# Two transformer layers: three gated mixers, cross attention, gated feed-forward, layer norms

A Trainium2 kernel in Tile, and a series of changes to it. Each change is traced through the code, then its result is given.

`make_program` lists weight chunks and matmul steps; the step loop emits each step's matmuls into one of 8 PSUM banks and runs the step's `POST` function one step later. Each weight chunk is loaded as a raw tile on `nc.sync`, then split into a rounded `whi` and a remainder `wlo`, so that three matmuls per product keep nearly full precision. `refill` splits chunks ahead of their use, up to `pairs` live chunks, and most large tiles share the 37 slots of tag `a4`. Attention, rope, recurrence and norm work is written as generators that `advance` moves by one stage per call, and `need` marks hold a step back until its operands have been issued. Cross-engine waits follow from the tracked tile accesses, and a tile's slot is free again after its last accessor.

## The inputs

The reference program's inputs, by name, type and shape:

~~~text
x: float32 [1, 512, 1024]
mem: float32 [1, 256, 1024]
w_in: float32 [2, 1024, 8192]
lam_qk: float32 [2, 4, 64]
diff_subln: float32 [2, 128]
conv_w: float32 [2, 4, 1024]
conv_b: float32 [2, 1024]
gate_w: float32 [2, 2, 16, 64, 64]
gate_b: float32 [2, 2, 1024]
lru_lambda: float32 [2, 1024]
w_br_a: float32 [2, 512, 1024]
w_br_b: float32 [2, 1024, 1024]
w_br_c: float32 [2, 512, 1024]
w_out: float32 [2, 1024, 1024]
ln1_g: float32 [2, 1024]
ln1_b: float32 [2, 1024]
xq: float32 [2, 1024, 1024]
xkv: float32 [2, 1024, 2048]
xo: float32 [2, 1024, 1024]
ln2_g: float32 [2, 1024]
ln2_b: float32 [2, 1024]
w_up: float32 [2, 1024, 5632]
w_down: float32 [2, 2816, 1024]
ln3_g: float32 [2, 1024]
ln3_b: float32 [2, 1024]
~~~

## The kernel

This version passes the check below.

~~~python
import math
from contextlib import ExitStack
import numpy as np
import concourse.bass as bass
import concourse.tile as tile
from concourse import mybir
from concourse.masks import make_identity
from concourse._compat import with_exitstack
F32 = mybir.dt.float32
F32R = mybir.dt.float32r
AF = mybir.ActivationFunctionType
ALU = mybir.AluOpType
AX = mybir.AxisListType
P = 128
D = 1024
S = 512
L = 2
MEM = 256
HID = 2816
NT = S // P
KT = D // P
ALPHA = (2 * L) ** 0.25
LN_EPS = 1e-5
COEF = 0.5 / ALPHA
EPS_LN = LN_EPS / (ALPHA * ALPHA)
GROUPS = ((0, 12), (12, 10))
OFF_AQ, OFF_AK, OFF_AV, OFF_RX, OFF_RG, OFF_CQ, OFF_CK, OFF_CV, OFF_GL = (
    0, 512, 1024, 1536, 2560, 3584, 4096, 4608, 5120)
NEG = -1.0e30
NCOLS = 65
class Step:
    def __init__(self, kind, chunks, **kw):
        self.kind = kind
        self.chunks = chunks
        self.act = None
        self.post = None
        self.pre = None
        self.need = ()
        self.pairs = 3
        self.__dict__.update(kw)
def make_program():
    chunks, steps = [], []
    def ch(name, l, k0, nk, c0, nc_):
        chunks.append((name, l, k0, nk, c0, nc_))
        return len(chunks) - 1
    def tile_step(name, l, c0, act, post, n0=0, n1=S, **kw):
        c = ch(name, l, 0, KT, c0, P)
        st = Step("a", [c], act=act, post=post, nk=KT, ncol=P, off=0, n0=n0, n1=n1, **kw)
        steps.append(st)
        return st
    def group(name, l, k0, nk, c0, act, post, pairs, tokens=NT, needs=None, pre=None):
        cs = [ch(name, l, k0 + 2 * k, 2, c0, 512) for k in range(nk // 2)]
        for t in range(tokens):
            st = Step("b", cs, act=act, post=post + (t,), t=t, pairs=pairs)
            if needs:
                st.need = tuple(n.format(t=t) for n in needs)
            if pre and t == 0:
                st.pre = pre
            steps.append(st)
    for l in range(L):
        def a_heads(h0, h1):
            for h in range(h0, h1):
                tile_step("w_in", l, OFF_AQ + P * h, "x", ("rope", l, "A", h, 0), pairs=6)
                tile_step("w_in", l, OFF_AK + P * h, "x", ("rope", l, "A", h, 1), pairs=6)
        if l == 0:
            a_heads(0, 2)
            group("w_in", l, 0, KT, OFF_AV, "x", ("v", l, "A"), 6)
            a_heads(2, 4)
        else:
            group("w_in", l, 0, KT, OFF_AV, "x", ("v", l, "A"), 6,
                  needs=("x%d_3_{t}" % (l - 1),))
            a_heads(0, 4)
        def c_pair(u):
            tile_step("w_in", l, OFF_CQ + P * u, "x", ("rope", l, "C", u, 0))
            tile_step("w_in", l, OFF_CK + P * u, "x", ("rope", l, "C", u, 1))
        def gates(br, *ns):
            for n in ns:
                tile_step("w_in", l, OFF_GL + {"A": 0, "B": D, "C": 2 * D}[br] + P * n, "x",
                          ("gate", l, br, n))
        def project(br, n):
            c = ch({"A": "w_br_a", "C": "w_br_c"}[br], l, 0, 4, P * n, 2 * P)
            for m in (0, 1):
                steps.append(Step("a", [c], act="o" + br, post=("merge", l, br, n + m), nk=4,
                                  ncol=2 * P, off=P * m, n0=0, n1=S, need=("o%s%d" % (br, l),)))
        group("w_in", l, 0, KT, OFF_CV, "x", ("v", l, "C"), 6)
        gates("A", *range(KT))
        c_pair(0)
        gates("C", 0)
        c_pair(1)
        project("A", 0)
        project("A", 2)
        c_pair(2)
        project("A", 4)
        project("A", 6)
        c_pair(3)
        for n in range(KT):
            st = tile_step("w_in", l, OFF_RX + P * n, "x", ("rx", l, n))
            if n == 0:
                st.pre = ("gw", l)
            tile_step("w_in", l, OFF_RG + P * n, "x", ("rg", l, n))
            if n < KT - 1:
                gates("C", n + 1)
            if n in (3, 4, 5, 7):
                project("C", {3: 0, 4: 2, 5: 4, 7: 6}[n])
        for n in range(KT):
            tile_step("w_in", l, OFF_GL + D + P * n, "x", ("gate", l, "B", n))
        for n in range(KT):
            tile_step("w_br_b", l, P * n, "oB", ("merge", l, "B", n), need=("oB%d" % l,),
                      pre=("mem", l) if n == 5 else None)
        for kt in range(2):
            tile_step("xkv", l, P * kt, "mem", ("memk", l, kt), n0=0, n1=MEM, pairs=5)
        for h in range(2):
            group("w_out", l, 0, KT, 512 * h, "m", ("ln", l, 1, h), 5,
                  needs=("m%d" % l,))
        for kt in range(2, KT):
            tile_step("xkv", l, P * kt, "mem", ("memk", l, kt), n0=0, n1=MEM, pairs=5)
        group("xkv", l, 0, KT, D, "mem", ("memv", l, 0), 6, tokens=2)
        for kt in range(KT):
            tile_step("xq", l, P * kt, "x", ("xq", l, kt), pairs=4,
                      need=tuple("x%d_1_%d" % (l, t) for t in range(NT)))
        group("xkv", l, 0, KT, D + 512, "mem", ("memv", l, 1), 5, tokens=2)
        for h in range(2):
            group("xo", l, 0, KT, 512 * h, "ox", ("ln", l, 2, h), 6,
                  needs=("ox%d_{t}" % l,))
        for gi, (j0, nj) in enumerate(GROUPS):
            if gi == 0:
                cs = [ch("w_up", l, 0, KT, HID * (i % 2) + P * (i // 2), P) for i in range(4)]
                for hf in range(2):
                    for i in range(4):
                        steps.append(Step(
                            "a", [cs[i]], act="x", nk=KT, ncol=P, off=0,
                            n0=256 * hf, n1=256 * hf + 256, bank="up%d" % i,
                            post=("up", l, i // 2, i % 2) if hf else None, pairs=6,
                            need=("x%d_2_%d" % (l, 2 * hf), "x%d_2_%d" % (l, 2 * hf + 1))))
            for j in range(j0 + (2 if gi == 0 else 0), j0 + nj):
                tile_step("w_up", l, P * j, "x", ("up", l, j, 0), pairs=6)
                tile_step("w_up", l, HID + P * j, "x", ("up", l, j, 1), pairs=6)
            for h in range(2):
                group("w_down", l, j0, nj, 512 * h, "h",
                      ("ln", l, 3, h) if gi else ("acc", l, h), 7)
    return chunks, steps
@with_exitstack
def kernel_body(
    ctx: ExitStack,
    tc: tile.TileContext,
    x_in: bass.AP,
    xT_in: bass.AP,
    memT_in: bass.AP,
    wts: bass.AP,
    cols_in: bass.AP,
    gw_in: bass.AP,
    lam_in: bass.AP,
    lnp_in: bass.AP,
    tabs_in: bass.AP,
    out: bass.AP,
):
    nc = tc.nc
    chunks, steps = make_program()
    NCH = len(chunks)
    cp = ctx.enter_context(tc.tile_pool(name="cp", bufs=1))
    big = ctx.enter_context(tc.tile_pool(name="big", bufs=1))
    psp = ctx.enter_context(tc.tile_pool(name="psp", bufs=1, space=bass.MemoryType.PSUM))
    ctx.enter_context(tc.manual_schedule())
    count = [0]
    def nm(s):
        count[0] += 1
        return "%s_%d" % (s, count[0])
    def a4(s, shape, dt=F32):
        return big.tile([P] + shape, dt, tag="a4", name=nm(s), bufs=37)
    def t2(s, width=S):
        return big.tile([P, width], F32, tag="t2", name=nm(s), bufs=16)
    def t2r(s):
        return big.tile([P, S], F32R, tag="t2", name=nm(s), bufs=16)
    def small(s):
        return big.tile([P, 16], F32, tag="sm", name=nm(s), bufs=24)
    def bank(s="ps"):
        return psp.tile([P, 512], F32, tag="bank", name=nm(s), bufs=8)
    def f(ap):
        return ap.bitcast(F32)
    V, A, G, T = nc.vector, nc.scalar, nc.gpsimd, nc.tensor
    def const(s, shape):
        return cp.tile([P] + shape, F32, tag=s, name=s)
    x_res = [const("x%d" % t, [D]) for t in range(NT)]
    tabs = const("tabs", [4, S])
    ropeC, ropeS, maskA, maskC = (tabs[:, i, :] for i in range(4))
    ident = const("ident", [P])
    cols = const("cols", [L, NCOLS])
    hb = const("hb", [L, 16])
    sp4 = const("sp4", [L, KT])
    nsp4 = const("nsp4", [L, KT])
    gain = const("gain", [L])
    neglam = const("neglam", [L])
    expo = const("expo", [1])
    def conv_w(l, k, n):
        return cols[:, l, k * 8 + n:k * 8 + n + 1]
    def conv_b(l, n):
        return cols[:, l, 32 + n:33 + n]
    last_use = [0] * NCH
    first_use = [None] * NCH
    for s, st in enumerate(steps):
        for c in st.chunks:
            last_use[c] = s
            if first_use[c] is None:
                first_use[c] = s
    raws, hi, lo, late = {}, {}, {}, []
    ptr = {"raw": 0, "split": 0}
    RAW_AHEAD = 3
    def load_raw():
        c = ptr["raw"]
        if c >= NCH:
            return
        raws[c] = a4("raw", [1024])
        nc.sync.dma_start(raws[c], wts[c])
        ptr["raw"] += 1
    def split_chunk(s):
        c = ptr["split"]
        while ptr["raw"] <= c:
            load_raw()
        h, lw, raw = a4("whi", [1024], F32R), a4("wlo", [1024], F32R), raws.pop(c)
        A.copy(h, raw)
        hi[c], lo[c] = h, lw
        late.append((lw, raw, h, G if chunks[c][0] == "xkv" and chunks[c][4] < D else V))
        ptr["split"] += 1
    def flush():
        for lw, raw, h, eng in late:
            eng.tensor_tensor(lw, raw, f(h), ALU.subtract)
        late.clear()
        while ptr["raw"] < min(NCH, ptr["split"] + RAW_AHEAD):
            load_raw()
    def refill(s, pairs, limit):
        n = 0
        while ptr["split"] < NCH and n < limit:
            done = sum(1 for c in hi if last_use[c] <= s)
            if len(hi) - done >= pairs:
                break
            split_chunk(min(s, len(steps) - 1))
            n += 1
        for c in [c for c in hi if last_use[c] <= s]:
            del hi[c], lo[c]
    acts = {}
    done = {}
    active, queue, fresh, arriving = [], [], [], []
    def mark(k):
        done[k] = done.get(k, 0) + 1
    goals = {}
    for l in range(L):
        goals["oA%d" % l] = goals["oC%d" % l] = 16
        goals["oB%d" % l] = KT
        goals["m%d" % l] = KT
        for t in range(NT):
            goals["ox%d_%d" % (l, t)] = 4
    def met(k):
        return done.get(k, 0) >= goals.get(k, 1)
    def step_side(g):
        try:
            next(g)
            return True
        except StopIteration:
            return False
    def advance():
        for g in list(active):
            if not step_side(g):
                active.remove(g)
        for _ in range({"x": 2, "y": 4}.get(queue[0][0], 1) if queue else 0):
            if queue:
                g = queue.pop(0)[1]
                if step_side(g):
                    active.append(g)
        active.extend(fresh)
        fresh.clear()
        queue.extend(arriving)
        arriving.clear()
    def new_act(name, n):
        acts[name] = [(a4(name + "h", [2, S], F32R), a4(name + "l", [2, S], F32R))
                      for _ in range((n + 1) // 2)]
        return acts[name]
    def act_of(name, kt):
        h, lw = acts[name][kt // 2]
        return h[:, kt % 2, :], lw[:, kt % 2, :]
    def scores(sc, qk, c, i, w):
        qh, ql, kk = qk
        r = slice(64 * c, 64 * c + 64)
        T.matmul(sc[:, :w], qh[:, c, i * P:(i + 1) * P], kk[:, c, :w], start=True, stop=False)
        T.matmul(sc[:, :w], ql[r, i * P:(i + 1) * P], kk[r, c, :w], start=False, stop=True)
    def attn_a(l, h, i, qk):
        w = (i + 1) * P
        st = small("st")
        pr = [t2("pr"), t2("pr")]
        for c in range(2):
            sc = bank("sc")
            scores(sc, qk, c, i, w)
            V.tensor_tensor_reduce(pr[c][:, :w], sc[:, :w], maskA[:, (3 - i) * P:], -0.125, -NEG,
                                   ALU.add, ALU.min, st[:, c:c + 1])
        for c in range(2):
            A.activation(pr[c][:, :w], pr[c][:, :w], AF.Exp, scale=-1.0, bias=st[:, c:c + 1],
                         accum_out=st[:, 2 + c:3 + c])
        yield
        V.reciprocal(st[:, 4:6], st[:, 2:4])
        V.tensor_scalar(st[:, 6:7], st[:, 5:6], neglam[:, l:l + 1], None, ALU.mult)
        V.tensor_scalar(pr[0][:, :w], pr[0][:, :w], st[:, 4:5], None, ALU.mult)
        V.scalar_tensor_tensor(pr[0][:, :w], pr[1][:, :w], st[:, 6:7], pr[0][:, :w],
                               ALU.mult, ALU.add)
        yield
        tp = bank("tp")
        for j in range(i + 1):
            T.transpose(tp[:, j * P:(j + 1) * P], pr[0][:, j * P:(j + 1) * P], ident)
        wT = t2("wT")
        A.copy(wT[:, :w], tp[:, :w])
        yield
        o = bank("o")
        for j in range(i + 1):
            T.matmul(o[:, :P], wT[:, j * P:(j + 1) * P], acts["vA"][j][:, h * P:(h + 1) * P],
                     start=(j == 0), stop=(j == i))
        on = t2("on")
        A.activation(on[:, P:2 * P], o[:, :P], AF.Square, scale=1.0 / math.sqrt(P),
                     accum_out=st[:, 7:8])
        V.tensor_scalar(st[:, 8:9], st[:, 7:8], LN_EPS, None, ALU.add)
        G.tensor_tensor(st[:, 9:10], st[:, 8:9], expo, ALU.pow)
        yield
        V.tensor_scalar(on[:, :P], o[:, :P], st[:, 9:10], None, ALU.mult)
        yield
        ot = bank("ot")
        T.transpose(ot[:, :P], on[:, :P], ident)
        dh, dl = (a[:, i * P:(i + 1) * P] for a in act_of("oA", h))
        A.activation(dh, ot[:, :P], AF.Copy, scale=gain[:, l:l + 1])
        V.scalar_tensor_tensor(dl, ot[:, :P], gain[:, l:l + 1], f(dh), ALU.mult, ALU.subtract)
        mark("oA%d" % l)
    def attn_c(l, u, i, qk):
        w = (i + 1) * P
        st = small("st")
        pr = [t2("pr"), t2("pr")]
        for c in range(2):
            sc = bank("sc")
            scores(sc, qk, c, i, w)
            V.tensor_tensor_reduce(pr[c][:, :w], sc[:, :w], maskC[:, (3 - i) * P:], -0.125, -NEG,
                                   ALU.add, ALU.min, st[:, c:c + 1])
        for c in range(2):
            A.activation(pr[c][:, :w], pr[c][:, :w], AF.Exp, scale=-1.0, bias=st[:, c:c + 1],
                         accum_out=st[:, 2 + c:3 + c])
        yield
        V.reciprocal(st[:, 4:6], st[:, 2:4])
        for c in range(2):
            V.tensor_scalar(pr[c][:, :w], pr[c][:, :w], st[:, 4 + c:5 + c], None, ALU.mult)
        yield
        wT = [t2("wT"), t2("wT")]
        for c in range(2):
            tp = bank("tp")
            for j in range(i + 1):
                T.transpose(tp[:, j * P:(j + 1) * P], pr[c][:, j * P:(j + 1) * P], ident)
            A.copy(wT[c][:, :w], tp[:, :w])
        yield
        o = bank("o")
        for c in range(2):
            for j in range(i + 1):
                T.matmul(o[64 * c:64 * c + 64, :P],
                         acts["vC"][j][:, (2 * u + c) * 64:(2 * u + c + 1) * 64],
                         wT[c][:, j * P:(j + 1) * P], start=(j == 0), stop=(j == i))
        dh, dl = (a[:, i * P:(i + 1) * P] for a in act_of("oC", u))
        A.copy(dh, o[:, :P])
        V.tensor_tensor(dl, o[:, :P], f(dh), ALU.subtract)
        mark("oC%d" % l)
    def attn_x(l, h, i, q):
        st = small("st")
        sc = bank("sc")
        for k in range(2):
            T.matmul(sc[:, :MEM], q[:, k, i * P:(i + 1) * P],
                     acts["mk"][h // 2][:, 2 * (h % 2) + k, :], start=(k == 0), stop=(k == 1))
        pr = t2("pr")
        V.tensor_reduce(st[:, 0:1], sc[:, :MEM], axis=AX.X, op=ALU.max)
        V.tensor_scalar(st[:, 1:2], st[:, 0:1], -0.0625, None, ALU.mult)
        A.activation(pr[:, :MEM], sc[:, :MEM], AF.Exp, scale=0.0625, bias=st[:, 1:2],
                     accum_out=st[:, 2:3])
        V.reciprocal(st[:, 3:4], st[:, 2:3])
        V.tensor_scalar(pr[:, :MEM], pr[:, :MEM], st[:, 3:4], None, ALU.mult)
        yield
        tp = bank("tp")
        for j in range(2):
            T.transpose(tp[:, j * P:(j + 1) * P], pr[:, j * P:(j + 1) * P], ident)
        wT = t2("wT")
        A.copy(wT[:, :MEM], tp[:, :MEM])
        yield
        o = bank("o")
        for k in range(2):
            for j in range(2):
                T.matmul(o[:, k * P:(k + 1) * P],
                         acts["mv"][j][:, h * 256 + k * P:h * 256 + (k + 1) * P],
                         wT[:, j * P:(j + 1) * P], start=(j == 0), stop=(j == 1))
        oh, ol = acts["ox"][h]
        ov = o[:, :2 * P].rearrange("p (a b) -> p a b", a=2)
        A.copy(oh[:, :, i * P:(i + 1) * P], ov)
        V.tensor_tensor(ol[:, :, i * P:(i + 1) * P], ov, f(oh[:, :, i * P:(i + 1) * P]),
                        ALU.subtract)
        mark("ox%d_%d" % (l, i))
    lnst, lnp = {}, {}
    def ln_item(l, which, t, waits):
        st, xt = lnst.pop(t), x_res[t]
        gb, bb = lnp["g"], lnp["b"]
        V.bn_aggr(st[:, 12:14], st[:, 0:12])
        V.tensor_scalar(st[:, 14:15], st[:, 13:14], EPS_LN, None, ALU.add)
        G.tensor_tensor(st[:, 15:16], st[:, 14:15], expo, ALU.pow)
        V.scalar_tensor_tensor(xt, xt, st[:, 12:13], gb, ALU.subtract, ALU.mult)
        V.scalar_tensor_tensor(xt, xt, st[:, 15:16], bb, ALU.mult, ALU.add)
        if l == L - 1 and which == 3:
            nc.sync.dma_start(out[t * P:(t + 1) * P, :], xt)
            return
        for _ in range(waits):
            yield
        if t == 0:
            new_act("x", KT)
        for q in range(2):
            tp = bank("tp")
            for k in range(4):
                T.transpose(tp[:, k * P:(k + 1) * P],
                            xt[:, (4 * q + k) * P:(4 * q + k + 1) * P], ident)
            for k in range(2):
                xh, xl = acts["x"][2 * q + k]
                src = tp[:, 2 * k * P:2 * (k + 1) * P].rearrange("p (a b) -> p a b", a=2)
                dh, dl = xh[:, :, t * P:(t + 1) * P], xl[:, :, t * P:(t + 1) * P]
                A.copy(dh, src)
                V.tensor_tensor(dl, src, f(dh), ALU.subtract)
        mark("x%d_%d_%d" % (l, which, t))
    bt = {}
    def b_item(l, n):
        xc = bt.pop(("xc", n))
        yield
        yield
        gwt = acts["gw"][n // 4]
        zr, zi = bank("zr"), bank("zi")
        T.matmul(zr, gwt[:, n % 4, 0, :], xc, start=True, stop=True)
        T.matmul(zi, gwt[:, n % 4, 1, :], xc, start=True, stop=True)
        tr, ti = t2("tr"), t2("ti")
        A.activation(tr, zr, AF.Tanh, scale=0.5, bias=hb[:, l, n:n + 1])
        A.activation(ti, zi, AF.Tanh, scale=0.5, bias=hb[:, l, 8 + n:9 + n])
        yield
        if n % 2 == 0:
            bt["m"] = a4("m", [2, S])
        mp = bt["m"]
        a, m = t2("a"), mp[:, n % 2, :]
        A.activation(a, tr, AF.Exp, scale=nsp4[:, l, n:n + 1], bias=nsp4[:, l, n:n + 1])
        A.activation(tr, tr, AF.Tanh, scale=sp4[:, l, n:n + 1], bias=sp4[:, l, n:n + 1])
        A.activation(m, a, AF.Square)
        V.scalar_tensor_tensor(ti, ti, 1.0, xc, ALU.add, ALU.mult)
        yield
        V.scalar_tensor_tensor(m, m, 1.0, tr, ALU.add, ALU.mult)
        bt[("s", n)] = (a, ti, m)
        if n % 2 == 0:
            return
        yield
        A.activation(mp, mp, AF.Sqrt, scale=0.25)
        yield
        for k in (n - 1, n):
            a, ti, m = bt[("s", k)]
            G.tensor_tensor(ti, ti, m, ALU.mult)
        yield
        for k in (n - 1, n):
            a, ti, m = bt.pop(("s", k))
            V.tensor_tensor_scan(m, a, ti, 0.0, ALU.mult, ALU.add)
            V.scalar_tensor_tensor(m, bt.pop(("ge", k)), 0.5, m, ALU.mult, ALU.mult)
            dh, dl = act_of("oB", k)
            A.copy(dh, m)
            V.tensor_tensor(dl, m, f(dh), ALU.subtract)
            mark("oB%d" % l)
    store = {}
    def rope_item(ps, l, br, h, which):
        raw, sh = t2("raw"), t2("sh")
        A.copy(raw, ps)
        V.stream_shuffle(sh, ps, [(j + 8) % 16 if j < 16 else j for j in range(32)])
        G.tensor_tensor(raw, raw, ropeC, ALU.mult)
        G.tensor_tensor(sh, sh, ropeS, ALU.mult)
        yield
        st = a4("qk" + br, [2, S], F32R)
        a, b = slice(0, 64), slice(64, P)
        V.tensor_tensor(raw, raw, sh, ALU.add)
        A.copy(st[a, 0, :], raw[a])
        A.copy(st[b, 1, :], raw[b])
        yield
        if which == 0:
            ql = t2r("ql")
            V.tensor_tensor(ql[a], raw[a], f(st[a, 0, :]), ALU.subtract)
            V.tensor_tensor(ql[b], raw[b], f(st[b, 1, :]), ALU.subtract)
            nc.sync.dma_start(f(st[b, 0, :]), f(st[a, 0, :]))
            nc.sync.dma_start(f(st[a, 1, :]), f(st[b, 1, :]))
            store[br, h] = (st, ql)
            return
        V.tensor_tensor(st[b, 0, :], raw[a], f(st[a, 0, :]), ALU.subtract)
        V.tensor_tensor(st[a, 1, :], raw[b], f(st[b, 1, :]), ALU.subtract)
        qk = store.pop((br, h)) + (st,)
        if h == 0:
            new_act("o" + br, 4)
        make = attn_a if br == "A" else attn_c
        launch = [(br, make(l, h, i, qk)) for i in range(NT)]
        if done.get("v%s%d" % (br, l), 0) < NT:
            store.setdefault("wait" + br, []).extend(launch)
        else:
            arriving.extend(launch)
    def post_rope(ps, l, br, h, which):
        g = rope_item(ps, l, br, h, which)
        next(g)
        fresh.append(g)
    def post_v(ps, l, br, t):
        if t == 0:
            acts["v" + br] = []
        if t % 2 == 0:
            store["v"] = a4("v" + br, [2, S])
        d = store["v"][:, t % 2, :]
        acts["v" + br].append(d)
        A.copy(d, ps)
        mark("v%s%d" % (br, l))
        if t == NT - 1:
            arriving.extend(store.pop("wait" + br, []))
    def post_gate(ps, l, br, n):
        if n % 2 == 0:
            store["g", br, n // 2] = a4("g", [2, S])
        A.activation(store["g", br, n // 2][:, n % 2, :], ps, AF.Tanh, scale=0.5)
    def post_merge(ps, l, br, n):
        g = store["g", br, n // 2][:, n % 2, :]
        if br == "A":
            if n % 2 == 0:
                store[("acc", n // 2)] = a4("acc", [2, S])
            V.scalar_tensor_tensor(store[("acc", n // 2)][:, n % 2, :], g, 1.0, ps,
                                   ALU.add, ALU.mult)
            return
        acc = store[("acc", n // 2)][:, n % 2, :]
        V.scalar_tensor_tensor(g, g, 1.0, ps, ALU.add, ALU.mult)
        V.tensor_tensor(acc, acc, g, ALU.add)
        if br == "B":
            if n == 0:
                acts["m"] = []
            if n % 2 == 0:
                acts["m"].append((a4("mh", [2, S], F32R), a4("ml", [2, S], F32R)))
            dh, dl = act_of("m", n)
            A.copy(dh, acc)
            V.tensor_tensor(dl, acc, f(dh), ALU.subtract)
            mark("m%d" % l)
    def post_rx(ps, l, n):
        if n == 0:
            acts["oB"] = []
        if n % 2 == 0:
            acts["oB"].append((a4("bh", [2, S], F32R), a4("bl", [2, S], F32R)))
        xc = t2("xc")
        V.tensor_scalar(xc, ps, conv_w(l, 3, n), conv_b(l, n), ALU.mult, ALU.add)
        for k in range(2, -1, -1):
            V.scalar_tensor_tensor(xc[:, 3 - k:], ps[:, :S - 3 + k], conv_w(l, k, n), xc[:, 3 - k:],
                                   ALU.mult, ALU.add)
        bt[("xc", n)] = xc
        g = b_item(l, n)
        next(g)
        fresh.append(g)
    def post_rg(ps, l, n):
        q, ge = t2("gq"), t2("ge")
        A.activation(q, ps, AF.Square)
        V.tensor_scalar(q, q, 0.044715, 1.0, ALU.mult, ALU.add)
        V.tensor_tensor(q, q, ps, ALU.mult)
        A.activation(q, q, AF.Tanh, scale=math.sqrt(2.0 / math.pi))
        V.scalar_tensor_tensor(ge, q, 1.0, ps, ALU.add, ALU.mult)
        bt[("ge", n)] = ge
    def post_ln(ps, l, which, half, t):
        if half == 0:
            lnst[t] = small("ln")
            if t == 0:
                load_lnp(l, which)
        xs = x_res[t][:, half * 512:(half + 1) * 512]
        co = {1: COEF, 2: 1.0 / ALPHA, 3: COEF}[which]
        V.scalar_tensor_tensor(xs, ps, co, xs, ALU.mult, ALU.add)
        V.bn_stats(lnst[t][:, 6 * half:6 * half + 6], xs)
        if half == 1:
            waits = 3 if which == 1 or (which == 2 and t == NT - 1) else 1
            g = ln_item(l, which, t, waits)
            if step_side(g):
                fresh.append(g)
    def load_lnp(l, which):
        for i, k in enumerate("gb"):
            tl = a4("ln" + k, [1024])
            nc.sync.dma_start(tl, lnp_in[l, which - 1, i].partition_broadcast(P))
            lnp[k] = tl
    def post_acc(ps, l, half, t):
        xs = x_res[t][:, half * 512:(half + 1) * 512]
        V.scalar_tensor_tensor(xs, ps, COEF, xs, ALU.mult, ALU.add)
    def post_memk(ps, l, kt):
        if kt == 0:
            acts["mk"] = [a4("mk", [4, MEM]), a4("mk", [4, MEM])]
        A.copy(acts["mk"][kt // 4][:, kt % 4, :], ps[:, :MEM])
    def post_memv(ps, l, half, t):
        if half == 0 and t == 0:
            acts["mv"] = [a4("mv", [1024]), a4("mv", [1024])]
        A.copy(acts["mv"][t][:, 512 * half:512 * half + 512], ps)
        if half == 1 and t == 1:
            mark("vx%d" % l)
            arriving.extend(store.pop("waitX", []))
    def post_xq(ps, l, kt):
        h = kt // 2
        if kt == 0:
            new_act("ox", KT)
        if kt % 2 == 0:
            store["xq"] = a4("xq", [2, S])
        A.copy(store["xq"][:, kt % 2, :], ps)
        if kt % 2 == 1:
            items = [("x" if h < 3 else "y", attn_x(l, h, i, store["xq"])) for i in range(NT)]
            if h < 2 or "vx%d" % l in done:
                arriving.extend(items)
            else:
                store.setdefault("waitX", []).extend(items)
    def post_up(ps, l, j, which):
        if which == 0:
            g = t2("fg")
            A.activation(g, ps, AF.Tanh, scale=0.5)
            V.scalar_tensor_tensor(g, g, 1.0, ps, ALU.add, ALU.mult)
            store["fg", j] = g
            return
        g = store.pop(("fg", j))
        if j in (GROUPS[0][0], GROUPS[1][0]):
            acts["h"] = []
            store["j0"] = j
        if (j - store["j0"]) % 2 == 0:
            acts["h"].append((a4("hh", [2, S], F32R), a4("hl", [2, S], F32R)))
        dh, dl = act_of("h", j - store["j0"])
        V.tensor_tensor(g, g, ps, ALU.mult)
        A.copy(dh, g)
        V.tensor_tensor(dl, g, f(dh), ALU.subtract)
    POST = {"rope": post_rope, "v": post_v, "gate": post_gate, "merge": post_merge, "rx": post_rx,
            "rg": post_rg, "ln": post_ln, "acc": post_acc, "memk": post_memk, "memv": post_memv,
            "xq": post_xq, "up": post_up}
    def split_act(pairs, raws_):
        for (h, lw), r in zip(pairs, raws_):
            A.copy(h, r)
            V.tensor_tensor(lw, r, f(h), ALU.subtract)
    def pre_mem(l):
        rs = []
        acts["mem"] = []
        for q in range(2):
            r = a4("mraw", [4, MEM])
            nc.sync.dma_start(r, memT_in[:, 4 * q:4 * q + 4, :])
            h, lw = a4("mh", [4, MEM], F32R), a4("ml", [4, MEM], F32R)
            A.copy(h, r)
            V.tensor_tensor(lw, r, f(h), ALU.subtract)
            acts["mem"].append((h, lw))
    def pre_gw(l):
        acts["gw"] = []
        for q in range(2):
            g = a4("gw", [4, 2, P])
            nc.sync.dma_start(g, gw_in[l, :, 4 * q:4 * q + 4])
            acts["gw"].append(g)
    PRE = {"mem": pre_mem, "gw": pre_gw}
    banks = {}
    def emit_main(st):
        if st.kind == "a":
            key = getattr(st, "bank", None)
            if key is None:
                ps = bank("ps")
            else:
                if key not in banks:
                    banks[key] = bank("ps")
                ps = banks[key]
                if st.post:
                    del banks[key]
            c = st.chunks[0]
            for kt in range(st.nk):
                if st.act == "mem":
                    mh, ml = acts["mem"][kt // 4]
                    xh, xl = mh[:, kt % 4, :], ml[:, kt % 4, :]
                else:
                    xh, xl = act_of(st.act, kt)
                o = kt * st.ncol + st.off
                wh, wl = hi[c][:, o:o + P], lo[c][:, o:o + P]
                xh, xl = xh[:, st.n0:st.n1], xl[:, st.n0:st.n1]
                pv = ps[:, st.n0:st.n1]
                T.matmul(pv, wh, xh, start=(kt == 0), stop=False)
                T.matmul(pv, wh, xl, start=False, stop=False)
                T.matmul(pv, wl, xh, start=False, stop=(kt == st.nk - 1))
            return ps
        ps = bank("ps")
        n = 2 * len(st.chunks)
        for i in range(n):
            c = st.chunks[i // 2]
            if st.act == "mem":
                mh, ml = acts["mem"][i // 4]
                xh, xl = mh[:, i % 4, :], ml[:, i % 4, :]
            else:
                xh, xl = act_of(st.act, i)
            xh, xl = xh[:, st.t * P:(st.t + 1) * P], xl[:, st.t * P:(st.t + 1) * P]
            o = 512 * (i % 2)
            wh, wl = hi[c][:, o:o + 512], lo[c][:, o:o + 512]
            T.matmul(ps, xh, wh, start=(i == 0), stop=False)
            T.matmul(ps, xh, wl, start=False, stop=False)
            T.matmul(ps, xl, wh, start=False, stop=(i == n - 1))
        return ps
    load_raw()
    xr = []
    for q in range(4):
        r = a4("xr", [2, S])
        nc.sync.dma_start(r, xT_in[:, 2 * q:2 * q + 2, :])
        xr.append(r)
    load_raw()
    nc.sync.dma_start(tabs, tabs_in)
    new_act("x", KT)
    h0, l0, r0 = a4("whi", [1024], F32R), a4("wlo", [1024], F32R), raws.pop(0)
    A.copy(h0, r0)
    V.tensor_tensor(l0, r0, f(h0), ALU.subtract)
    hi[0], lo[0] = h0, l0
    ptr["split"] = 1
    split_act(acts["x"], xr)
    make_identity(nc, ident)
    V.memset(expo, -0.5)
    def setup_params():
        nc.sync.dma_start(cols, cols_in.rearrange("l p c -> p l c"))
        lq = t2("lq")
        nc.sync.dma_start(lq, lam_in.partition_broadcast(P))
        for t in range(NT):
            nc.sync.dma_start(x_res[t], x_in[t * P:(t + 1) * P, :])
        for l in range(L):
            A.activation(hb[:, l, :], cols[:, l, 40:56], AF.Copy, scale=0.5)
            li = 0.8 - 0.6 * math.exp(-0.3 * l)
            V.tensor_scalar(gain[:, l:l + 1], cols[:, l, 64:65], 1.0 - li, None, ALU.mult)
        s1 = small("s1")
        pr = t2("lp")
        for l in range(L):
            o = l * 256
            V.tensor_tensor(pr[:, o:o + 64], lq[:, o:o + 64], lq[:, o + 64:o + 128], ALU.mult)
            V.tensor_tensor(pr[:, o + 64:o + 128], lq[:, o + 128:o + 192], lq[:, o + 192:o + 256],
                            ALU.mult)
            V.tensor_reduce(s1[:, 2 * l:2 * l + 2],
                            pr[:, o:o + 128].rearrange("p (a b) -> p a b", a=2),
                            axis=AX.X, op=ALU.add)
        A.activation(s1[:, 4:8], s1[:, 0:4], AF.Exp)
        for l in range(L):
            li = 0.8 - 0.6 * math.exp(-0.3 * l)
            V.scalar_tensor_tensor(neglam[:, l:l + 1], s1[:, 5 + 2 * l:6 + 2 * l], -li,
                                   s1[:, 4 + 2 * l:5 + 2 * l], ALU.add, ALU.subtract)
    def setup_decay():
        s1, e, z, acc = small("s1"), small("e"), small("z"), small("acc")
        lam = cols[:, :, 56:64]
        zz, ee, aa = (t.rearrange("p (l n) -> p l n", l=2) for t in (z, e, acc))
        V.tensor_scalar(zz, lam, -1.0, None, ALU.mult)
        V.tensor_tensor(aa, zz, lam, ALU.max)
        A.activation(e, acc, AF.Exp, scale=-1.0)
        V.tensor_scalar(acc, e, 2.0, None, ALU.add)
        V.reciprocal(acc, acc)
        V.tensor_tensor(e, e, acc, ALU.mult)
        V.tensor_tensor(s1, e, e, ALU.mult)
        V.tensor_scalar(acc, s1, 1.0 / 21.0, None, ALU.mult)
        for k in range(9, 0, -1):
            V.scalar_tensor_tensor(acc, acc, 1.0 / (2 * k + 1), s1, ALU.add, ALU.mult)
        V.scalar_tensor_tensor(acc, acc, 1.0, e, ALU.add, ALU.mult)
        V.tensor_scalar(z, z, 0.0, 4.0, ALU.max, ALU.mult)
        fl = sp4.rearrange("p l n -> p (l n)")
        V.scalar_tensor_tensor(fl, acc, 8.0, z, ALU.mult, ALU.add)
        V.tensor_scalar(nsp4.rearrange("p l n -> p (l n)"), fl, -1.0, None, ALU.mult)
    prev = None
    refill(-1, 2, 1)
    flush()
    for s, st in enumerate(steps):
        if s:
            refill(s - 1, steps[s - 1].pairs, 2)
        while ptr["split"] <= max(st.chunks):
            split_chunk(s)
        if late and ptr["split"] - len(late) <= max(st.chunks):
            flush()
        if prev is not None and prev[0].post:
            POST[prev[0].post[0]](prev[1], *prev[0].post[1:])
        if s == 1:
            setup_params()
        if s == 20:
            setup_decay()
        if st.pre:
            PRE[st.pre[0]](*st.pre[1:])
        advance()
        while not all(met(k) for k in st.need):
            assert active or queue or fresh or arriving, (s, st.need)
            advance()
        prev = (st, emit_main(st))
        flush()
    POST[prev[0].post[0]](prev[1], *prev[0].post[1:])
    while active or queue or fresh or arriving:
        advance()
_INS = ["x_in", "xT_in", "memT_in", "wts", "cols_in", "gw_in", "lam_in", "lnp_in", "tabs_in"]
def _tables():
    pos = np.arange(S, dtype=np.float32)
    half = 8
    inv = np.power(np.float32(500000.0), (-2.0 * np.arange(half, dtype=np.float32) / 16).astype(np.float32))
    ang = (pos[None, :] * inv[:, None].astype(np.float32)).astype(np.float32)
    cos, sin = np.cos(ang), np.sin(ang)
    tabs = np.zeros((P, 4, S), np.float32)
    tabs[:, 0, :] = 1.0
    for b in (0, 64):
        tabs[b:b + 8, 0], tabs[b + 8:b + 16, 0] = cos, cos
        tabs[b:b + 8, 1], tabs[b + 8:b + 16, 1] = -sin, sin
    d = 384 + np.arange(P)[:, None] - np.arange(S)[None, :]
    tabs[:, 2] = np.where(d >= 0, 0.0, NEG)
    c = ((d >= 0) & (d <= 128)).astype(int) + ((d >= 0) & (d % 4 == 0)) + ((d >= 0) & (d % 16 == 0))
    tabs[:, 3] = np.where(c > 0, 8.0 * np.log(np.maximum(c, 1)), NEG)
    return tabs
def _layout(inp):
    inp = {k: np.asarray(v) for k, v in inp.items()}
    chunks, _ = make_program()
    wts = np.empty((len(chunks), P, 1024), np.float32)
    for i, (name, l, k0, nk, c0, ncol) in enumerate(chunks):
        w = inp[name][l][k0 * P:(k0 + nk) * P, c0:c0 + ncol]
        wts[i] = w.reshape(nk, P, ncol).transpose(1, 0, 2).reshape(P, 1024)
    x = inp["x"].reshape(S, D)
    xT = x.T.reshape(KT, P, S).transpose(1, 0, 2)
    memT = inp["mem"].reshape(MEM, D).T.reshape(KT, P, MEM).transpose(1, 0, 2)
    cols = np.zeros((L, P, NCOLS), np.float32)
    gw = np.zeros((L, P, KT, 2, P), np.float32)
    lnp = np.empty((L, 3, 2, D), np.float32)
    for l in range(L):
        for k in range(4):
            cols[l, :, k * 8:(k + 1) * 8] = inp["conv_w"][l, k].reshape(8, P).T
        cols[l, :, 32:40] = inp["conv_b"][l].reshape(8, P).T
        for g in range(2):
            cols[l, :, 40 + 8 * g:48 + 8 * g] = inp["gate_b"][l, g].reshape(8, P).T
            for n in range(16):
                o = 64 * (n % 2)
                gw[l, o:o + 64, n // 2, g, o:o + 64] = inp["gate_w"][l, g, n]
        cols[l, :, 56:64] = inp["lru_lambda"][l].reshape(8, P).T
        cols[l, :, 64] = inp["diff_subln"][l]
        for i in range(3):
            lnp[l, i, 0] = inp["ln%d_g" % (i + 1)][l]
            lnp[l, i, 1] = inp["ln%d_b" % (i + 1)][l]
    return {"x_in": x, "xT_in": xT, "memT_in": memT, "wts": wts, "cols_in": cols, "gw_in": gw,
            "lam_in": inp["lam_qk"].reshape(-1), "lnp_in": lnp, "tabs_in": _tables()}
def kernel(**inputs):
    import concourse.bacc as _bacc
    from concourse.bass_utils import run_bass_kernel_spmd as _run
    laid = _layout(inputs)
    nc = _bacc.Bacc("TRN2", target_bir_lowering=False, num_devices=1)
    arrays, args = {}, []
    for name in _INS:
        a = np.ascontiguousarray(laid[name])
        arrays[f"in_{name}_dram"] = a
        args.append(nc.dram_tensor(f"in_{name}_dram", a.shape, F32, kind="ExternalInput").ap())
    args.append(nc.dram_tensor("out_0_dram", (S, D), F32, kind="ExternalOutput").ap())
    with tile.TileContext(nc) as tc:
        kernel_body(tc, *args)
    r = _run(nc, [arrays], core_ids=[0])
    return np.asarray(r.results[0]["out_0_dram"]).reshape(1, S, D)
~~~

## The check

Each version is built for the chip and then run in the instruction-level simulator with its race detector on. The run must end, and the outputs must be finite and agree with the reference within bounds. A version can fail by a data race (a PSUM bank conflict among them), a semaphore race, a deadlock, NaN or inf, wrong values, a read of memory that it has not written, or a refusal by the build. The simulator fills memory that was never written with NaN and refuses most reads of bytes that still belong to an earlier tile. Tile gives a tile its slot at its first write; tiles of one tag take their slots in the order in which the code first writes them, while other ready work may be reordered; a deadlock over slots is found when the kernel is built.

## Change 1, to the kernel above

~~~diff
--- before.py
+++ after.py
@@ -202,7 +202,7 @@
             last_use[c] = s
             if first_use[c] is None:
                 first_use[c] = s
-    raws, hi, lo, late = {}, {}, {}, []
+    raws, hi, lo = {}, {}, {}
     ptr = {"raw": 0, "split": 0}
     RAW_AHEAD = 3
     def load_raw():
@@ -218,15 +218,9 @@
             load_raw()
         h, lw, raw = a4("whi", [1024], F32R), a4("wlo", [1024], F32R), raws.pop(c)
         A.copy(h, raw)
+        V.tensor_tensor(lw, raw, f(h), ALU.subtract)
         hi[c], lo[c] = h, lw
-        late.append((lw, raw, h, G if chunks[c][0] == "xkv" and chunks[c][4] < D else V))
         ptr["split"] += 1
-    def flush():
-        for lw, raw, h, eng in late:
-            eng.tensor_tensor(lw, raw, f(h), ALU.subtract)
-        late.clear()
-        while ptr["raw"] < min(NCH, ptr["split"] + RAW_AHEAD):
-            load_raw()
     def refill(s, pairs, limit):
         n = 0
         while ptr["split"] < NCH and n < limit:
@@ -237,6 +231,8 @@
             n += 1
         for c in [c for c in hi if last_use[c] <= s]:
             del hi[c], lo[c]
+        while ptr["raw"] < min(NCH, ptr["split"] + RAW_AHEAD):
+            load_raw()
     acts = {}
     done = {}
     active, queue, fresh, arriving = [], [], [], []
@@ -261,7 +257,7 @@
         for g in list(active):
             if not step_side(g):
                 active.remove(g)
-        for _ in range({"x": 2, "y": 4}.get(queue[0][0], 1) if queue else 0):
+        for _ in range(2 if queue and queue[0][0] == "x" else 1):
             if queue:
                 g = queue.pop(0)[1]
                 if step_side(g):
@@ -316,7 +312,6 @@
                      accum_out=st[:, 7:8])
         V.tensor_scalar(st[:, 8:9], st[:, 7:8], LN_EPS, None, ALU.add)
         G.tensor_tensor(st[:, 9:10], st[:, 8:9], expo, ALU.pow)
-        yield
         V.tensor_scalar(on[:, :P], o[:, :P], st[:, 9:10], None, ALU.mult)
         yield
         ot = bank("ot")
@@ -564,7 +559,7 @@
         V.scalar_tensor_tensor(xs, ps, co, xs, ALU.mult, ALU.add)
         V.bn_stats(lnst[t][:, 6 * half:6 * half + 6], xs)
         if half == 1:
-            waits = 3 if which == 1 or (which == 2 and t == NT - 1) else 1
+            waits = 2 if which == 2 and t == NT - 1 else 1
             g = ln_item(l, which, t, waits)
             if step_side(g):
                 fresh.append(g)
@@ -586,7 +581,7 @@
         A.copy(acts["mv"][t][:, 512 * half:512 * half + 512], ps)
         if half == 1 and t == 1:
             mark("vx%d" % l)
-            arriving.extend(store.pop("waitX", []))
+            queue.extend(store.pop("waitX", []))
     def post_xq(ps, l, kt):
         h = kt // 2
         if kt == 0:
@@ -595,7 +590,7 @@
             store["xq"] = a4("xq", [2, S])
         A.copy(store["xq"][:, kt % 2, :], ps)
         if kt % 2 == 1:
-            items = [("x" if h < 3 else "y", attn_x(l, h, i, store["xq"])) for i in range(NT)]
+            items = [("x", attn_x(l, h, i, store["xq"])) for i in range(NT)]
             if h < 2 or "vx%d" % l in done:
                 arriving.extend(items)
             else:
@@ -747,14 +742,11 @@
         V.tensor_scalar(nsp4.rearrange("p l n -> p (l n)"), fl, -1.0, None, ALU.mult)
     prev = None
     refill(-1, 2, 1)
-    flush()
     for s, st in enumerate(steps):
         if s:
             refill(s - 1, steps[s - 1].pairs, 2)
         while ptr["split"] <= max(st.chunks):
             split_chunk(s)
-        if late and ptr["split"] - len(late) <= max(st.chunks):
-            flush()
         if prev is not None and prev[0].post:
             POST[prev[0].post[0]](prev[1], *prev[0].post[1:])
         if s == 1:
@@ -765,10 +757,10 @@
             PRE[st.pre[0]](*st.pre[1:])
         advance()
         while not all(met(k) for k in st.need):
+            print('forced', s, st.post, st.need)
             assert active or queue or fresh or arriving, (s, st.need)
             advance()
         prev = (st, emit_main(st))
-        flush()
     POST[prev[0].post[0]](prev[1], *prev[0].post[1:])
     while active or queue or fresh or arriving:
         advance()
~~~

The change computes `lo` inside `split_chunk`, moves raw prefetch into `refill`, shortens `ln_item` waits, drops an `attn_a` yield, and alters queue rates and how `waitX` items enter. Two things are to be checked: whether `a4` has slots when `new_act("x")` tiles are written among the `w_out` steps, and whether `attn_x` items put straight into `queue` read only written `mk`, `mv` and `xq`.

Step 94 is the first `w_out` step of half 1. Its `post_ln` runs in step 95, and with one wait its `ln_item` reaches `new_act("x", KT)` in step 96. Live `a4` tiles there are: 8 `m` tiles, which steps 96 and 97 still read; five weight pairs, chunks 86 to 90, 10 tiles; 3 raws; 4 `mem` tiles; one written `mk` tile; 2 `lnp` tiles. That is 28, and the 8 new `x` tiles make 36 of 37 slots. The old `x` tiles had their last read in the branch-B gate steps.

The `waitX` items are the eight of heads 2 and 3. They enter `queue` in `post_memv` at step 116, after `A.copy(acts["mv"][t][:, 512 * half:512 * half + 512], ps)` for the last token tile. The last `mk` copy was issued in step 104. Each item got its `xq` tile as an argument after both halves were copied, in steps 112 and 114. The items popped in step 116 thus read only tiles whose writes stand earlier in the program, and the tracked accesses order them.

Verdict: it passes the check.

Result: the version passed the check.

## Change 2, on top of change 1

~~~diff
--- before.py
+++ after.py
@@ -85,7 +85,7 @@
         group("w_in", l, 0, KT, OFF_CV, "x", ("v", l, "C"), 6)
         gates("A", *range(KT))
         c_pair(0)
-        gates("C", 0)
+        gates("C", 0, 1)
         c_pair(1)
         project("A", 0)
         project("A", 2)
@@ -93,15 +93,14 @@
         project("A", 4)
         project("A", 6)
         c_pair(3)
+        gates("C", *range(2, KT))
+        for n in range(0, KT, 2):
+            project("C", n)
         for n in range(KT):
             st = tile_step("w_in", l, OFF_RX + P * n, "x", ("rx", l, n))
             if n == 0:
                 st.pre = ("gw", l)
             tile_step("w_in", l, OFF_RG + P * n, "x", ("rg", l, n))
-            if n < KT - 1:
-                gates("C", n + 1)
-            if n in (3, 4, 5, 7):
-                project("C", {3: 0, 4: 2, 5: 4, 7: 6}[n])
         for n in range(KT):
             tile_step("w_in", l, OFF_GL + D + P * n, "x", ("gate", l, "B", n))
         for n in range(KT):
@@ -290,7 +289,6 @@
         for c in range(2):
             A.activation(pr[c][:, :w], pr[c][:, :w], AF.Exp, scale=-1.0, bias=st[:, c:c + 1],
                          accum_out=st[:, 2 + c:3 + c])
-        yield
         V.reciprocal(st[:, 4:6], st[:, 2:4])
         V.tensor_scalar(st[:, 6:7], st[:, 5:6], neglam[:, l:l + 1], None, ALU.mult)
         V.tensor_scalar(pr[0][:, :w], pr[0][:, :w], st[:, 4:5], None, ALU.mult)
@@ -332,7 +330,6 @@
         for c in range(2):
             A.activation(pr[c][:, :w], pr[c][:, :w], AF.Exp, scale=-1.0, bias=st[:, c:c + 1],
                          accum_out=st[:, 2 + c:3 + c])
-        yield
         V.reciprocal(st[:, 4:6], st[:, 2:4])
         for c in range(2):
             V.tensor_scalar(pr[c][:, :w], pr[c][:, :w], st[:, 4 + c:5 + c], None, ALU.mult)
@@ -456,19 +453,17 @@
             V.tensor_tensor(dl, m, f(dh), ALU.subtract)
             mark("oB%d" % l)
     store = {}
-    def rope_item(ps, l, br, h, which):
+    def post_rope(ps, l, br, h, which):
         raw, sh = t2("raw"), t2("sh")
         A.copy(raw, ps)
         V.stream_shuffle(sh, ps, [(j + 8) % 16 if j < 16 else j for j in range(32)])
         G.tensor_tensor(raw, raw, ropeC, ALU.mult)
         G.tensor_tensor(sh, sh, ropeS, ALU.mult)
-        yield
+        V.tensor_tensor(raw, raw, sh, ALU.add)
         st = a4("qk" + br, [2, S], F32R)
         a, b = slice(0, 64), slice(64, P)
-        V.tensor_tensor(raw, raw, sh, ALU.add)
         A.copy(st[a, 0, :], raw[a])
         A.copy(st[b, 1, :], raw[b])
-        yield
         if which == 0:
             ql = t2r("ql")
             V.tensor_tensor(ql[a], raw[a], f(st[a, 0, :]), ALU.subtract)
@@ -484,14 +479,10 @@
             new_act("o" + br, 4)
         make = attn_a if br == "A" else attn_c
         launch = [(br, make(l, h, i, qk)) for i in range(NT)]
-        if done.get("v%s%d" % (br, l), 0) < NT:
-            store.setdefault("wait" + br, []).extend(launch)
+        if br == "A" and done.get("vA%d" % l, 0) < NT:
+            store.setdefault("waitA", []).extend(launch)
         else:
             arriving.extend(launch)
-    def post_rope(ps, l, br, h, which):
-        g = rope_item(ps, l, br, h, which)
-        next(g)
-        fresh.append(g)
     def post_v(ps, l, br, t):
         if t == 0:
             acts["v" + br] = []
@@ -501,14 +492,14 @@
         acts["v" + br].append(d)
         A.copy(d, ps)
         mark("v%s%d" % (br, l))
-        if t == NT - 1:
-            arriving.extend(store.pop("wait" + br, []))
+        if t == NT - 1 and br == "A":
+            arriving.extend(store.pop("waitA", []))
     def post_gate(ps, l, br, n):
         if n % 2 == 0:
-            store["g", br, n // 2] = a4("g", [2, S])
-        A.activation(store["g", br, n // 2][:, n % 2, :], ps, AF.Tanh, scale=0.5)
+            store[("g", n // 2)] = a4("g", [2, S])
+        A.activation(store[("g", n // 2)][:, n % 2, :], ps, AF.Tanh, scale=0.5)
     def post_merge(ps, l, br, n):
-        g = store["g", br, n // 2][:, n % 2, :]
+        g = store[("g", n // 2)][:, n % 2, :]
         if br == "A":
             if n % 2 == 0:
                 store[("acc", n // 2)] = a4("acc", [2, S])
@@ -559,7 +550,7 @@
         V.scalar_tensor_tensor(xs, ps, co, xs, ALU.mult, ALU.add)
         V.bn_stats(lnst[t][:, 6 * half:6 * half + 6], xs)
         if half == 1:
-            waits = 2 if which == 2 and t == NT - 1 else 1
+            waits = 3 if which == 1 or (which == 2 and t == NT - 1) else 1
             g = ln_item(l, which, t, waits)
             if step_side(g):
                 fresh.append(g)
@@ -581,7 +572,7 @@
         A.copy(acts["mv"][t][:, 512 * half:512 * half + 512], ps)
         if half == 1 and t == 1:
             mark("vx%d" % l)
-            queue.extend(store.pop("waitX", []))
+            arriving.extend(store.pop("waitX", []))
     def post_xq(ps, l, kt):
         h = kt // 2
         if kt == 0:
@@ -706,7 +697,7 @@
             A.activation(hb[:, l, :], cols[:, l, 40:56], AF.Copy, scale=0.5)
             li = 0.8 - 0.6 * math.exp(-0.3 * l)
             V.tensor_scalar(gain[:, l:l + 1], cols[:, l, 64:65], 1.0 - li, None, ALU.mult)
-        s1 = small("s1")
+        s1, e, z, acc = small("s1"), small("e"), small("z"), small("acc")
         pr = t2("lp")
         for l in range(L):
             o = l * 256
@@ -721,8 +712,6 @@
             li = 0.8 - 0.6 * math.exp(-0.3 * l)
             V.scalar_tensor_tensor(neglam[:, l:l + 1], s1[:, 5 + 2 * l:6 + 2 * l], -li,
                                    s1[:, 4 + 2 * l:5 + 2 * l], ALU.add, ALU.subtract)
-    def setup_decay():
-        s1, e, z, acc = small("s1"), small("e"), small("z"), small("acc")
         lam = cols[:, :, 56:64]
         zz, ee, aa = (t.rearrange("p (l n) -> p l n", l=2) for t in (z, e, acc))
         V.tensor_scalar(zz, lam, -1.0, None, ALU.mult)
@@ -751,8 +740,6 @@
             POST[prev[0].post[0]](prev[1], *prev[0].post[1:])
         if s == 1:
             setup_params()
-        if s == 20:
-            setup_decay()
         if st.pre:
             PRE[st.pre[0]](*st.pre[1:])
         advance()
~~~

Branch-C gates and projections move ahead of the RX/RG steps, gate tiles are keyed by `n // 2` alone, rope and softmax yields go, and decay setup joins `setup_params`. Two things are to be checked: whether each `post_merge` finds its own branch's gate under `store[("g", n // 2)]`, and whether `a4` slots suffice for the `g`, `acc`, `qk` and `o` tiles live together.

`post_gate` now stores under `store[("g", n // 2)]`, without the branch. `gates("A", *range(KT))` fills keys 0 to 3 in the posts of steps 16 to 23. `gates("C", 0, 1)` follows as steps 26 and 27, and its `n` 0 puts a new tile under key 0. `project("A", 0)` comes after that, as steps 30 and 31. Its `post_merge` takes `g = store[("g", n // 2)]` and gets branch C's Tanh values for `n` 0 and 1.

Keys 1 to 3 are still branch A's when `project("A", 2)` to `project("A", 6)` read them, because `gates("C", *range(2, KT))` stands after `c_pair(3)`. So two of the eight A products, 256 of 1024 columns, are weighted with the wrong gate, in both layers.

Slots do not stop it. At the last A projection the `a4` tiles are 8 `x`, 4 `oA`, 4 `oC`, 4 `acc`, 2 `g`, 2 `vC`, one `qk` pair, 6 weight tiles and 3 raws: 35 of 37. Every tile read is written, and the sum in `acc` is finite but wrong.

Verdict: it gives wrong values.

Result: the version gave wrong values.

~~~text
output 0 (1, 512, 1024): relative error 2.460e-01 (under 2e-2 is asked for); farthest at (0, 120, 816): -0.8354376554489136 for -2.096536159515381
~~~

## Change 3, to the kernel above

~~~diff
--- before.py
+++ after.py
@@ -753,7 +753,6 @@
             refill(s - 1, steps[s - 1].pairs, 2)
         while ptr["split"] <= max(st.chunks):
             split_chunk(s)
-        if late and ptr["split"] - len(late) <= max(st.chunks):
             flush()
         if prev is not None and prev[0].post:
             POST[prev[0].post[0]](prev[1], *prev[0].post[1:])
@@ -765,6 +764,7 @@
             PRE[st.pre[0]](*st.pre[1:])
         advance()
         while not all(met(k) for k in st.need):
+            print('forced', s, st.post, st.need)
             assert active or queue or fresh or arriving, (s, st.need)
             advance()
         prev = (st, emit_main(st))
~~~

The step loop's guard on `late` goes, which puts that `flush()` inside the loop calling `split_chunk(s)`, and a print is added to the forced-advance loop. Two things are to be checked: whether `lo[c]` for every chunk in `st.chunks` is written before `emit_main` reads it, and whether raw loads issued by `flush()` between splits find `a4` slots whose earlier tiles are released.

After chunk 0, whose `wlo` is written before the loop, `lo[c]` is written by `flush` alone, from the entries that `split_chunk` put on `late`. Calls remain before the loop, inside `while ptr["split"] <= max(st.chunks)`, and after `emit_main`. Step 89 ends with chunks up to 84 split and flushed.

Step 90, the first `w_out` step, uses chunks 82 to 85. `refill(89, 5, 2)` has 82, 83 and 84 live, is allowed five, and splits 85 and 86. With `ptr["split"]` at 87 against a maximum of 85, the while loop is skipped together with its `flush()`. `emit_main` walks `i` from 0 to 7, and `c = st.chunks[i // 2]` is 85 for the last two. `wl` there is a `wlo` tile that has had no write and holds no slot of its own, so the matmul reads bytes an earlier `a4` tile still owns. The write follows in the `flush()` after `emit_main`.

Up to this step `refill` was ahead every time, so the while loop has made no trip and no raw load has stood between two splits of one step. The raws, three unsplit after each `flush`, play no part.

Verdict: it reads memory that it has not written, or goes out of bounds.

Result: the version read memory that it had not written, or went out of bounds.

~~~text
RuntimeError: Attempt to read data for sbuf tensor wlo_867_4474 (id: 619) accessed memory that's potentially conflicting with
  - whi_831_4277 (line 169, id: 588)
~~~

## Change 4, on top of change 1

~~~diff
--- before.py
+++ after.py
@@ -559,7 +559,7 @@
         V.scalar_tensor_tensor(xs, ps, co, xs, ALU.mult, ALU.add)
         V.bn_stats(lnst[t][:, 6 * half:6 * half + 6], xs)
         if half == 1:
-            waits = 2 if which == 2 and t == NT - 1 else 1
+            waits = 3 if which == 1 or (which == 2 and t == NT - 1) else 1
             g = ln_item(l, which, t, waits)
             if step_side(g):
                 fresh.append(g)
@@ -581,7 +581,7 @@
         A.copy(acts["mv"][t][:, 512 * half:512 * half + 512], ps)
         if half == 1 and t == 1:
             mark("vx%d" % l)
-            queue.extend(store.pop("waitX", []))
+            arriving.extend(store.pop("waitX", []))
     def post_xq(ps, l, kt):
         h = kt // 2
         if kt == 0:
~~~

The change lengthens the `ln_item` waits to three for the first norm and for the second norm's last token tile, and sends `waitX` items to `arriving` instead of `queue`. Two things are to be checked: whether the later-written `acts["x"]` tiles are complete and have `a4` slots before steps read them, and whether all deferred `attn_x` items finish before the `xo` steps read `acts["ox"]`.

Step 94's `post_ln` runs in step 95 and stops at the first of three yields; steps 96 and 97 take the others, and step 98 writes the `x` tiles. The last read of the 8 `m` tiles was step 97. Live in step 98 are 6 weight tiles, 3 raws, 4 `mem`, 1 `mk`, 2 `lnp` and the 8 new `x`: 24 of 37. Token tiles 1 to 3 follow in steps 99 to 101, and the next reader of `x` is `xq` at step 106, whose `need` names all four marks. In the second norm, token tile 3 writes in step 127 into tiles that token tile 0 already holds; its readers start at step 128 and also need its mark.

The eight `waitX` items enter `arriving` in step 116 and `queue` at the end of that step's `advance`. The first `xo` step is 116 too and needs `ox%d_{t}`, with goal 4. The loop `while not all(met(k) for k in st.need)` pops two items per pass; the fifth pass ends head 3's first items. Each later `xo` step needs its own four marks, so `acts["ox"]` is written before it is read.

Verdict: it passes the check.

Result: the version passed the check.

## Change 5, on top of change 4

~~~diff
--- before.py
+++ after.py
@@ -706,7 +706,7 @@
             A.activation(hb[:, l, :], cols[:, l, 40:56], AF.Copy, scale=0.5)
             li = 0.8 - 0.6 * math.exp(-0.3 * l)
             V.tensor_scalar(gain[:, l:l + 1], cols[:, l, 64:65], 1.0 - li, None, ALU.mult)
-        s1 = small("s1")
+        s1, e, z, acc = small("s1"), small("e"), small("z"), small("acc")
         pr = t2("lp")
         for l in range(L):
             o = l * 256
@@ -721,8 +721,6 @@
             li = 0.8 - 0.6 * math.exp(-0.3 * l)
             V.scalar_tensor_tensor(neglam[:, l:l + 1], s1[:, 5 + 2 * l:6 + 2 * l], -li,
                                    s1[:, 4 + 2 * l:5 + 2 * l], ALU.add, ALU.subtract)
-    def setup_decay():
-        s1, e, z, acc = small("s1"), small("e"), small("z"), small("acc")
         lam = cols[:, :, 56:64]
         zz, ee, aa = (t.rearrange("p (l n) -> p l n", l=2) for t in (z, e, acc))
         V.tensor_scalar(zz, lam, -1.0, None, ALU.mult)
@@ -751,8 +749,6 @@
             POST[prev[0].post[0]](prev[1], *prev[0].post[1:])
         if s == 1:
             setup_params()
-        if s == 20:
-            setup_decay()
         if st.pre:
             PRE[st.pre[0]](*st.pre[1:])
         advance()
~~~

The change merges `setup_decay` into `setup_params`, so the decay constants are computed at step 1 instead of step 20 and share the tile `s1` with the lambda computation. Two things are to be checked: whether the reads of `s1` for `neglam` precede its overwrite by the square of `e`, and whether `cols` and the four `small` tiles are fully written before the code that reads them.

The lambda part writes `s1[:, 0:4]` with `V.tensor_reduce` and `s1[:, 4:8]` with `A.activation`. The last loop reads columns 4 and 5 for layer 0 and columns 6 and 7 for layer 1 into `neglam`. `V.tensor_tensor(s1, e, e, ALU.mult)` stands after that loop, on the same engine, and the write-after-read on the tile `s1` is tracked. It overwrites all 16 columns, and from there only the series reads `s1`. `neglam` has its values before that.

`nc.sync.dma_start(cols, ...)` is the first line of `setup_params` and fills all 65 columns per layer, so `lam`, columns 56 to 63, is written. `z` is written whole through `zz`, `acc` whole through `aa`, both 2 by 8, which is all 16 columns. `e` is then the Exp of `acc`. No read precedes these writes.

At step 1 no attention item exists, so the four tiles take 4 of the 24 `sm` slots. `sp4` and `nsp4` are ready at step 1, and their reader `b_item` starts after the first RX step.

Verdict: it passes the check.

Result: the version passed the check.

## Change 6, on top of change 4

~~~diff
--- before.py
+++ after.py
@@ -70,38 +70,36 @@
             group("w_in", l, 0, KT, OFF_AV, "x", ("v", l, "A"), 6,
                   needs=("x%d_3_{t}" % (l - 1),))
             a_heads(0, 4)
-        def c_pair(u):
+        group("w_in", l, 0, KT, OFF_CV, "x", ("v", l, "C"), 6)
+        for u in range(4):
             tile_step("w_in", l, OFF_CQ + P * u, "x", ("rope", l, "C", u, 0))
             tile_step("w_in", l, OFF_CK + P * u, "x", ("rope", l, "C", u, 1))
-        def gates(br, *ns):
-            for n in ns:
-                tile_step("w_in", l, OFF_GL + {"A": 0, "B": D, "C": 2 * D}[br] + P * n, "x",
-                          ("gate", l, br, n))
-        def project(br, n):
-            c = ch({"A": "w_br_a", "C": "w_br_c"}[br], l, 0, 4, P * n, 2 * P)
+        def branch(name, l, br, need):
+            for n in range(0, KT, 2):
+                if br == "C" and n == 0:
+                    continue
+                gates(l, br, n)
+                if br == "C" and n == 2:
+                    project(name, l, br, 0, need)
+                project(name, l, br, n, need)
+        def gates(l, br, n):
+            for m in (n, n + 1):
+                tile_step("w_in", l, OFF_GL + {"A": 0, "B": D, "C": 2 * D}[br] + P * m, "x",
+                          ("gate", l, br, m))
+        def project(name, l, br, n, need):
+            c = ch(name, l, 0, 4, P * n, 2 * P)
             for m in (0, 1):
-                steps.append(Step("a", [c], act="o" + br, post=("merge", l, br, n + m), nk=4,
-                                  ncol=2 * P, off=P * m, n0=0, n1=S, need=("o%s%d" % (br, l),)))
-        group("w_in", l, 0, KT, OFF_CV, "x", ("v", l, "C"), 6)
-        gates("A", *range(KT))
-        c_pair(0)
-        gates("C", 0)
-        c_pair(1)
-        project("A", 0)
-        project("A", 2)
-        c_pair(2)
-        project("A", 4)
-        project("A", 6)
-        c_pair(3)
+                st = Step("a", [c], act="o" + br, post=("merge", l, br, n + m), nk=4, ncol=2 * P,
+                          off=P * m, n0=0, n1=S, need=(need,))
+                steps.append(st)
+        branch("w_br_a", l, "A", "oA%d" % l)
+        gates(l, "C", 0)
+        branch("w_br_c", l, "C", "oC%d" % l)
         for n in range(KT):
             st = tile_step("w_in", l, OFF_RX + P * n, "x", ("rx", l, n))
             if n == 0:
                 st.pre = ("gw", l)
             tile_step("w_in", l, OFF_RG + P * n, "x", ("rg", l, n))
-            if n < KT - 1:
-                gates("C", n + 1)
-            if n in (3, 4, 5, 7):
-                project("C", {3: 0, 4: 2, 5: 4, 7: 6}[n])
         for n in range(KT):
             tile_step("w_in", l, OFF_GL + D + P * n, "x", ("gate", l, "B", n))
         for n in range(KT):
~~~

The program builder now emits all four branch-C rope pairs right after the `OFF_CV` group, then interleaves gates with projections for branch A and then C, before the RX/RG steps. Two things are to be checked: whether `a4` and `t2` slots suffice for the `qk` and `ql` tiles held by queued attention items, and whether every gate and `acc` tile is written before the `post_merge` that reads it.

The four C pairs are steps 16 to 23, while `advance` pops one attention item per step: the 16 A items in steps 9 to 24, the C items from step 25. `qk` tiles peak in step 24: two of A head 3, two each of C pairs 0 to 2, and the query of pair 3, together 9. With 8 `x`, 2 `vA`, 2 `vC`, 4 `oA`, 6 weight tiles and 3 raws that is 34 of 37 `a4` slots. For `t2`, before that step's `advance`, the rope items hold 5, the A items popped in steps 20 to 23 hold 5, and four `ql` are held: 14 of 16. The RX and RG steps now follow one another without branch-C steps between them: when `post_rg` runs in the step that ends a recurrence pair, that pair holds 6 `t2` tiles, the next pair 7, and the one after it `xc`, `gq` and `ge`: 16 of 16.

`branch` emits `gates(l, br, n)` before `project` of the same `n`. For C, `gates(l, "C", 0)` stands before the call, and `n` 2 emits `project(name, l, br, 0, need)` after its own gates. Posts follow step order and keys carry `br`, so each merge finds its own written gate. All A merges create their `acc` before any C merge adds to it, and B comes last. Each of the eight columns is merged once per branch.

Verdict: it passes the check.

Result: the version passed the check.

## Change 7, to the kernel above

~~~diff
--- before.py
+++ after.py
@@ -70,49 +70,44 @@
             group("w_in", l, 0, KT, OFF_AV, "x", ("v", l, "A"), 6,
                   needs=("x%d_3_{t}" % (l - 1),))
             a_heads(0, 4)
-        def c_pair(u):
+        group("w_in", l, 0, KT, OFF_CV, "x", ("v", l, "C"), 6)
+        for u in range(4):
             tile_step("w_in", l, OFF_CQ + P * u, "x", ("rope", l, "C", u, 0))
             tile_step("w_in", l, OFF_CK + P * u, "x", ("rope", l, "C", u, 1))
-        def gates(br, *ns):
-            for n in ns:
-                tile_step("w_in", l, OFF_GL + {"A": 0, "B": D, "C": 2 * D}[br] + P * n, "x",
-                          ("gate", l, br, n))
-        def project(br, n):
-            c = ch({"A": "w_br_a", "C": "w_br_c"}[br], l, 0, 4, P * n, 2 * P)
+        def branch(name, l, br, need):
+            for n in range(0, KT, 2):
+                if br == "C" and n == 0:
+                    continue
+                gates(l, br, n)
+                if br == "C" and n == 2:
+                    project(name, l, br, 0, need)
+                project(name, l, br, n, need)
+        def gates(l, br, n):
+            for m in (n, n + 1):
+                tile_step("w_in", l, OFF_GL + {"A": 0, "B": D, "C": 2 * D}[br] + P * m, "x",
+                          ("gate", l, br, m))
+        def project(name, l, br, n, need):
+            c = ch(name, l, 0, 4, P * n, 2 * P)
             for m in (0, 1):
-                steps.append(Step("a", [c], act="o" + br, post=("merge", l, br, n + m), nk=4,
-                                  ncol=2 * P, off=P * m, n0=0, n1=S, need=("o%s%d" % (br, l),)))
-        group("w_in", l, 0, KT, OFF_CV, "x", ("v", l, "C"), 6)
-        gates("A", *range(KT))
-        c_pair(0)
-        gates("C", 0)
-        c_pair(1)
-        project("A", 0)
-        project("A", 2)
-        c_pair(2)
-        project("A", 4)
-        project("A", 6)
-        c_pair(3)
+                st = Step("a", [c], act="o" + br, post=("merge", l, br, n + m), nk=4, ncol=2 * P,
+                          off=P * m, n0=0, n1=S, need=(need,))
+                steps.append(st)
+        branch("w_br_a", l, "A", "oA%d" % l)
+        gates(l, "C", 0)
+        branch("w_br_c", l, "C", "oC%d" % l)
         for n in range(KT):
             st = tile_step("w_in", l, OFF_RX + P * n, "x", ("rx", l, n))
             if n == 0:
                 st.pre = ("gw", l)
             tile_step("w_in", l, OFF_RG + P * n, "x", ("rg", l, n))
-            if n < KT - 1:
-                gates("C", n + 1)
-            if n in (3, 4, 5, 7):
-                project("C", {3: 0, 4: 2, 5: 4, 7: 6}[n])
         for n in range(KT):
             tile_step("w_in", l, OFF_GL + D + P * n, "x", ("gate", l, "B", n))
         for n in range(KT):
-            tile_step("w_br_b", l, P * n, "oB", ("merge", l, "B", n), need=("oB%d" % l,),
-                      pre=("mem", l) if n == 5 else None)
-        for kt in range(2):
-            tile_step("xkv", l, P * kt, "mem", ("memk", l, kt), n0=0, n1=MEM, pairs=5)
+            tile_step("w_br_b", l, P * n, "oB", ("merge", l, "B", n), need=("oB%d" % l,))
         for h in range(2):
             group("w_out", l, 0, KT, 512 * h, "m", ("ln", l, 1, h), 5,
-                  needs=("m%d" % l,))
-        for kt in range(2, KT):
+                  pre=("mem", l) if h == 0 else None, needs=("m%d" % l,))
+        for kt in range(KT):
             tile_step("xkv", l, P * kt, "mem", ("memk", l, kt), n0=0, n1=MEM, pairs=5)
         group("xkv", l, 0, KT, D, "mem", ("memv", l, 0), 6, tokens=2)
         for kt in range(KT):
~~~

The builder emits branch-C rope pairs together, interleaves gates with projections for A then C before RX/RG, and moves `pre_mem` and the first `memk` steps to `w_out` and after it. Two things are to be checked: whether `a4` and `t2` slots suffice for the `qk` and `ql` tiles of queued attention items, and whether `acts["mem"]` gets slots and is written before the `xkv` steps.

The A items are popped one per step in steps 9 to 24 and the C pairs are steps 16 to 23, so `qk` tiles pile up until step 24: two of A head 3, six of C pairs 0 to 2, one query of pair 3. Those 9 with 8 `x`, 2 `vA`, 2 `vC`, 4 `oA` and at most 9 weight and raw tiles give 34 of 37 `a4` slots. `attn_a` has six stages here. Before step 24's `advance` the items popped in steps 19 to 23 hold 6 `t2` tiles, the rope items 5, and four `ql` remain: 15 of 16. The RX and RG steps now follow one another without branch-C steps between them: when `post_rg` runs in the step that ends a recurrence pair, that pair holds 6 `t2` tiles, the next pair 7, and the one after it `xc`, `gq` and `ge`: 16 of 16.

`pre_mem` is now the `pre` of the first `w_out` step, step 88, and runs after the last `merge` of branch B. The `oB`, `g` and `acc` tiles had their last access by then. Live are 8 `m` tiles, four weight pairs and 3 raws, 19 slots; two `mraw` and four `mem` tiles make 25. The first `xkv` step is step 96, eight steps later, and it reads `acts["mem"]` after both halves were copied and subtracted in program order.

Verdict: it passes the check.

Result: the version passed the check.
